# Attention scores in both branches: split-operand layout of queries and keys, key loads, and paired half-height matmuls

A Trainium2 kernel in Tile, reviewed for correctness before it was run.

## The reference

~~~python
import jax, jax.numpy as jnp
from jax import lax
import numpy as np
D_MODEL = 1024
BATCH = 1
SEQ = 2048
DEPTH = 1
GRID_W = 64
HEAD_DIM = 64
A_HEADS = D_MODEL // (2 * HEAD_DIM)
A_KV_HEADS = A_HEADS // 4
A_WINDOW = 128
A_BLOCK = 128
B_HEADS = D_MODEL // (2 * HEAD_DIM)
B_KH_MAX = 8
B_KW = 16
D_FF = 4 * D_MODEL
EPS = 1e-6
A_WIDTH = A_HEADS * HEAD_DIM
A_KV_WIDTH = A_KV_HEADS * HEAD_DIM
B_WIDTH = B_HEADS * HEAD_DIM
IN_WIDTH = A_WIDTH + 2 * A_KV_WIDTH + 3 * B_WIDTH + 2 * D_MODEL
kernel_name = "hybrid_window_gqa_natten_gated_encoder"
def rms_norm(x, g):
    xf = x.astype(jnp.float32)
    var = jnp.mean(xf * xf, axis=-1, keepdims=True)
    return (xf * lax.rsqrt(var + EPS)).astype(x.dtype) * g
def alibi_slopes(n):
    return 2.0 ** (-8.0 * jnp.arange(1, n + 1, dtype=jnp.float32) / n)
def windowed_gqa(q, k, v, sink):
    b, s, _, d = q.shape
    nb = s // A_BLOCK
    grp = A_HEADS // A_KV_HEADS
    qb = q.reshape(b, nb, A_BLOCK, A_KV_HEADS, grp, d)
    pad = ((0, 0), (A_BLOCK, A_BLOCK), (0, 0), (0, 0))
    kp = jnp.pad(k, pad)
    vp = jnp.pad(v, pad)
    slopes = alibi_slopes(A_HEADS).reshape(A_KV_HEADS, grp)
    sink_f = sink.astype(jnp.float32).reshape(A_KV_HEADS, grp)
    scale = d ** -0.5
    def block(i):
        qi = qb[:, i]
        ki = lax.dynamic_slice_in_dim(kp, i * A_BLOCK, 3 * A_BLOCK, axis=1)
        vi = lax.dynamic_slice_in_dim(vp, i * A_BLOCK, 3 * A_BLOCK, axis=1)
        q_pos = i * A_BLOCK + jnp.arange(A_BLOCK)
        k_pos = (i - 1) * A_BLOCK + jnp.arange(3 * A_BLOCK)
        dist = jnp.abs(q_pos[:, None] - k_pos[None, :])
        valid = (dist <= A_WINDOW) & (k_pos[None, :] >= 0) & (k_pos[None, :] < s)
        sc = jnp.einsum('bqkgd,bskd->bkgqs', qi, ki).astype(jnp.float32) * scale
        sc = sc - slopes[:, :, None, None] * dist.astype(jnp.float32)
        sc = jnp.where(valid, sc, -jnp.inf)
        sink_col = jnp.broadcast_to(sink_f[None, :, :, None, None], sc.shape[:-1] + (1,))
        p = jax.nn.softmax(jnp.concatenate([sc, sink_col], axis=-1), axis=-1)[..., :-1]
        return jnp.einsum('bkgqs,bskd->bqkgd', p.astype(v.dtype), vi)
    out = lax.map(block, jnp.arange(nb))
    return jnp.moveaxis(out, 0, 1).reshape(b, s, A_WIDTH)
def neighborhood_attn(q, k, v, rpb):
    b, s, h, d = q.shape
    rows = s // GRID_W
    kh = min(B_KH_MAX, rows)
    qg = q.reshape(b, rows, GRID_W, h, d)
    kg = k.reshape(b, rows, GRID_W, h, d)
    vg = v.reshape(b, rows, GRID_W, h, d)
    cols = jnp.arange(GRID_W)
    col_start = jnp.clip(cols - B_KW // 2, 0, GRID_W - B_KW)
    col_idx = col_start[:, None] + jnp.arange(B_KW)[None, :]
    dc = col_idx - cols[:, None] + (B_KW - 1)
    rpb_f = rpb.astype(jnp.float32)
    scale = d ** -0.5
    def row(r):
        r0 = jnp.clip(r - kh // 2, 0, rows - kh)
        kr = lax.dynamic_slice_in_dim(kg, r0, kh, axis=1)
        vr = lax.dynamic_slice_in_dim(vg, r0, kh, axis=1)
        kn = kr[:, :, col_idx]
        vn = vr[:, :, col_idx]
        qr = lax.dynamic_index_in_dim(qg, r, axis=1, keepdims=False)
        sc = jnp.einsum('bchd,brckhd->bhcrk', qr, kn).astype(jnp.float32) * scale
        dr = r0 + jnp.arange(kh) - r + (B_KH_MAX - 1)
        bias = rpb_f[:, dr[:, None, None], dc[None, :, :]]
        sc = sc + jnp.transpose(bias, (0, 2, 1, 3))[None]
        p = jax.nn.softmax(sc.reshape(b, h, GRID_W, kh * B_KW), axis=-1)
        p = p.reshape(b, h, GRID_W, kh, B_KW).astype(v.dtype)
        return jnp.einsum('bhcrk,brckhd->bchd', p, vn)
    out = lax.map(row, jnp.arange(rows))
    return jnp.moveaxis(out, 0, 1).reshape(b, s, B_WIDTH)
def setup_inputs(seed: int = 0) -> dict:
    key = jax.random.key(seed)
    ks = jax.random.split(key, 14)
    f32 = jnp.float32
    def nrm(k, shape, scale):
        return jax.random.normal(k, shape, f32) * scale
    return {
        "x": nrm(ks[0], (BATCH, SEQ, D_MODEL), 1.0),
        "norm_mix": 1.0 + nrm(ks[1], (DEPTH, D_MODEL), 0.02),
        "w_in": nrm(ks[2], (DEPTH, D_MODEL, IN_WIDTH), D_MODEL ** -0.5),
        "b_gate": nrm(ks[3], (DEPTH, 2 * D_MODEL), 0.01),
        "sink": nrm(ks[4], (DEPTH, A_HEADS), 0.5),
        "rpb": nrm(ks[5], (DEPTH, B_HEADS, 2 * B_KH_MAX - 1, 2 * B_KW - 1), 0.1),
        "w_proj_a": nrm(ks[6], (DEPTH, A_WIDTH, D_MODEL), A_WIDTH ** -0.5),
        "w_proj_b": nrm(ks[7], (DEPTH, B_WIDTH, D_MODEL), B_WIDTH ** -0.5),
        "w_out": nrm(ks[8], (DEPTH, D_MODEL, D_MODEL), D_MODEL ** -0.5),
        "norm_mlp": 1.0 + nrm(ks[9], (DEPTH, D_MODEL), 0.02),
        "w_up": nrm(ks[10], (DEPTH, D_MODEL, D_FF), D_MODEL ** -0.5),
        "w_down": nrm(ks[11], (DEPTH, D_FF, D_MODEL), D_FF ** -0.5),
        "norm_final": 1.0 + nrm(ks[12], (D_MODEL,), 0.02),
    }
def reference(x, norm_mix, w_in, b_gate, sink, rpb, w_proj_a, w_proj_b, w_out,
              norm_mlp, w_up, w_down, norm_final):
    b, s, _ = x.shape
    sizes = [A_WIDTH, A_KV_WIDTH, A_KV_WIDTH, B_WIDTH, B_WIDTH, B_WIDTH, D_MODEL, D_MODEL]
    offsets = [int(o) for o in np.cumsum(sizes)[:-1]]
    for l in range(DEPTH):
        h = rms_norm(x, norm_mix[l])
        z = h @ w_in[l]
        q_a, k_a, v_a, q_b, k_b, v_b, g_a, g_b = jnp.split(z, offsets, axis=-1)
        y_a = windowed_gqa(q_a.reshape(b, s, A_HEADS, HEAD_DIM),
                           k_a.reshape(b, s, A_KV_HEADS, HEAD_DIM),
                           v_a.reshape(b, s, A_KV_HEADS, HEAD_DIM), sink[l])
        y_b = neighborhood_attn(q_b.reshape(b, s, B_HEADS, HEAD_DIM),
                                k_b.reshape(b, s, B_HEADS, HEAD_DIM),
                                v_b.reshape(b, s, B_HEADS, HEAD_DIM), rpb[l])
        gates = jax.nn.sigmoid((jnp.concatenate([g_a, g_b], axis=-1) + b_gate[l])
                               .astype(jnp.float32)).astype(x.dtype)
        merged = (gates[..., :D_MODEL] * (y_a @ w_proj_a[l])
                  + gates[..., D_MODEL:] * (y_b @ w_proj_b[l]))
        x = x + merged @ w_out[l]
        h2 = rms_norm(x, norm_mlp[l])
        x = x + jnp.square(jax.nn.relu(h2 @ w_up[l])) @ w_down[l]
    return rms_norm(x, norm_final)
_drawn_inputs = setup_inputs
def setup_inputs(seed=0):
    import zlib
    import numpy as np
    out = dict(_drawn_inputs(seed))
    spreads = {}
    factors = {'norm_mix': 8.0,
     'b_gate': 39.19,
     'sink': 8.0,
     'rpb': 6.998,
     'norm_mlp': 9.203,
     'norm_final': 8.252}
    for name, (base, spread) in spreads.items():
        noise = np.random.default_rng([zlib.crc32(name.encode()), seed]).standard_normal(out[name].shape)
        drawn = base * np.exp(spread * noise) if base else spread * noise
        out[name] = __import__('jax').numpy.asarray(drawn.astype(out[name].dtype))
    for name, factor in factors.items():
        out[name] = (out[name] * factor).astype(out[name].dtype)
    return out
~~~

## The kernel before

This version passed the check below.

Parts that the change does not touch are left out, as marked.

~~~python
from contextlib import ExitStack, nullcontext
import concourse.bass as bass
import concourse.tile as tile
from concourse import mybir
from concourse.masks import make_identity
from concourse._compat import with_exitstack
F32 = mybir.dt.float32
F32R = mybir.dt.float32r
AF = mybir.ActivationFunctionType
ALU = mybir.AluOpType
PSUM = bass.MemoryType.PSUM
DRAM = bass.MemoryType.DRAM
D = 1024
S = 2048
HD = 64
AH = 8
BH = 8
FF = 4096
EPS = 1e-6
P = 128
KC = D // P
NB = 4
BT = 512
ROWS = 32
GW = 64
NEG = -1.0e30
O_QA, O_KA, O_VA, O_QB, O_KB, O_VB, O_GA, O_GB = 0, 512, 640, 768, 1280, 1792, 2304, 3328
B_R0 = [0, 4, 12, 20]
B_NR = [12, 16, 16, 12]
B_C0 = [0, 8, 24, 40]
B_W = [24, 32, 32, 24]
B_USE = [(0, 1), (0, 2), (0, 2), (1, 2), (1, 2), (2, 2), (2, 2), (3, 1)]
T_ROWS = 26
T_RO = 12
T_COFF = [8, 8, 8, 15]
T_W = [24, 32, 32, 24]
JT = [0, 1, 1, 2]
IT = [0, 1, 1, 2]
def bias_layout():
    off, at = {}, 0
    start = []
    for j in (0, 1, 3):
        start.append(at)
        for i in (0, 1, 3):
            off[(JT[j], IT[i])] = at - start[-1]
            at += B_NR[i] * B_W[j]
        start.append(at)
    return off, start, at
def host_constants():
# ... lines 50 to 57 left out
    for j in (0, 1, 3):
        for i in (0, 1, 3):
            r = 8 * i + np.arange(8)[::-1]
            c = 16 * j + np.arange(16)[::-1]
            kr = B_R0[i] + np.arange(B_NR[i])
            kc = B_C0[j] + np.arange(B_W[j])
            rs = np.clip(r - 4, 0, ROWS - 8)
            cs = np.clip(c - 8, 0, GW - 16)
            okr = (kr[None] >= rs[:, None]) & (kr[None] < rs[:, None] + 8)
            okc = (kc[None] >= cs[:, None]) & (kc[None] < cs[:, None] + 16)
            ok = okr[:, None, :, None] & okc[None, :, None, :]
            n = B_NR[i] * B_W[j]
            ok = ok.reshape(128, B_NR[i] // 4, 4, B_W[j]).transpose(0, 1, 3, 2)
            mb[:, at : at + n] = np.where(ok.reshape(128, n), np.float32(0), np.float32(NEG))
            at += n
    return da, mb
@with_exitstack
def encoder_layer(ctx, tc, x, norm_mix, w_in, b_gate, sink, rpb, w_pa, w_pb, w_out,
                  norm_mlp, w_up, w_down, norm_final, dist_a, mask_b, out):
    nc = tc.nc
    V, A, G, PE, SY = nc.vector, nc.scalar, nc.gpsimd, nc.tensor, nc.sync
    def pool(name, side=None, space=None, stack=None):
# ... lines 80 to 84 left out
        return (stack or ctx).enter_context(tc.tile_pool(name=name, bufs=1, **kw))
# ... lines 86 to 92 left out
    def psum(tag, bufs):
        n_ps[0] += 1
        return pps[tag].tile([P, 512], F32, tag=tag, bufs=bufs, name=f"{tag}_{n_ps[0]}")
    n_t = [0]
    def T(pl, shape, dt, tag, bufs):
        n_t[0] += 1
        pl = pl[tag] if isinstance(pl, dict) else pl
        return pl.tile(shape, dt, tag=tag, bufs=bufs, name=f"{tag}_{n_t[0]}")
    ident = cp.tile([P, P], F32, name="ident")
    make_identity(nc, ident)
    g_mix = cp.tile([P, KC], F32, name="g_mix")
    bg = cp.tile([P, 24], F32, name="bg")
    sink_t = cp.tile([P, AH], F32, name="sink_t")
    power = cr.tile([P, 1], F32, name="power")
    G.memset(power, -0.5)
    warm = cp.tile([P, 1], F32, name="warm")
# ... lines 109 to 115 left out
    qs_a = [[dp.tile([P, 4, 8, P], F32, name=f"qs_a{g}{m}") for m in range(2)] for g in range(2)]
    ks_a = [dp.tile([2, P, S // 2], F32, name=f"ks_a{m}") for m in range(2)]
    vs_a = [dp.tile([2, P, 8, P], F32, name=f"vs_a{m}") for m in range(2)]
    qs_b = [dp.tile([2, P, 4, 4, P], F32, name=f"qs_b{t}") for t in range(4)]
    ks_b = [dp.tile([2, P, S], F32, name=f"ks_b{t}") for t in range(4)]
    vs_b = [dp.tile([4 * GW, 4, 512], F32, name=f"vs_b{t}") for t in range(4)]
    h1d = [dp.tile([D, BT], F32, name=f"h1d{b}") for b in range(2)]
    zg = [[dp.tile([2, D, BT], F32, name=f"zg{b}")] for b in range(NB)]
    y_a = [dp.tile([256, S], F32, name=f"y_a{g}") for g in range(2)]
    y_b = [dp.tile([P, S], F32, name=f"y_b{t}") for t in range(4)]
    x2d = [dp.tile([BT, D], F32, name=f"x2d{b}") for b in range(NB)]
    tabs = [dp.tile([BH, T_ROWS * w], F32, name=f"tab{n}") for n, w in enumerate((24, 32, 24))]
    pending = []
    def put(dst, src):
        pending.append((dst, src))
    def flush(keep=0, queue=A):
        while len(pending) > keep:
# ... lines 133 to 151 left out
    def mm3(ps, lh, ll, rh, rl, first, last):
        PE.matmul(ps, lh, rh, start=first, stop=False)
        PE.matmul(ps, lh, rl, start=False, stop=False)
        PE.matmul(ps, ll, rh, start=False, stop=last)
    def feature_tile(ps, hl, pages):
        hi, lo = pages
        for k in range(KC):
            mm3(ps, hl[:, 0, k, :], hl[:, 1, k, :], hi[k // 4][:, k % 4, :], lo[k // 4][:, k % 4, :],
                k == 0, k == KC - 1)
    last_dma = [None]
# ... lines 162 to 165 left out
    def rstd_shared(pl, t):
# ... lines 167 to 175 left out
        return r
    def rstd_of(pl, t, jp=None, mean=False):
        st = T(pl, [P, 4], F32, "st", 4)
        junk = T(pl if jp is None else jp, [P, 512], F32, "junk", 1)
# ... lines 180 to 186 left out
        return r
    def normalised(pl, tiles, jp=None, by_scalar=False):
        for t in tiles:
            if by_scalar:
                A.activation(t, t, AF.Copy, scale=rstd_of(pl, t, jp, True))
            else:
                V.tensor_scalar(t, t, rstd_of(pl, t, jp), float(D) ** 0.5, ALU.mult, ALU.mult)
# ... lines 194 to 214 left out
    def turned(ps, tiles, k):
        for t in range(4):
            PE.transpose(ps[:, t * P : (t + 1) * P], tiles[t][:, k * P : (k + 1) * P], ident)
    def add(eng, out, a, b, op=ALU.add):
        return eng.tensor_tensor(out=out, in0=a, in1=b, op=op).ins
    def split(src, hi, lo, eng):
        A.copy(hi, src)
        return eng.tensor_tensor(out=lo, in0=src, in1=hi.bitcast(F32), op=ALU.subtract).ins
    def mm3s(ps, lh, ll, rh, rl, first, last):
        PE.matmul(ps, lh, rh, start=first, stop=False, skip_group_check=True)
        PE.matmul(ps, lh, rl, start=False, stop=False, skip_group_check=True)
        PE.matmul(ps, ll, rh, start=False, stop=last, skip_group_check=True)
    def halves(t):
        return t[:, 0:2], t[:, 2:4]
# ... lines 229 to 231 left out
    PAGE = [P, 4, BT]
# ... lines 233 to 240 left out
    def zbank(pl, bufs=1):
        n_ps[0] += 1
        return pl.tile([P, 512], F32, tag="b", bufs=bufs, name=f"zb_{n_ps[0]}")
# ... lines 244 to 275 left out
    ORDER = (1, 2, 5, 6, 7, 4, 3)
    def in_weights(c, w):
        return [row_half(c, w, p) for p in range(2)]
    def left_parts(src, w, eng):
        hl = in_whl()[:, :, :, 0:w]
        last_part[0] = split(src, hl[:, 0], hl[:, 1], eng)
        return hl
    last_part, last_low = [None], [None]
    def in_left(ws, w, skip=(), behind=None):
        a11, a21 = ws[0][:, :, 0:w], ws[0][:, :, w : 2 * w]
        a12, a22 = ws[1][:, :, 0:w], ws[1][:, :, w : 2 * w]
        def parts(src, eng):
            return left_parts(src, w, eng)
        s1, s2 = None, None
        for n in ORDER:
            if n in skip:
                continue
            with tc.issue_after(behind[0]) if behind else nullcontext():
                if n == 5:
                    s1 = in_sum()[:, :, 0:w]
                    add(V, s1, a21, a22)
                elif n == 6:
                    add(V, a21, a11, a21, ALU.subtract)
                    s2 = in_sum()[:, :, 0:w]
                    add(V, s2, a22, a21, ALU.subtract)
                elif n == 3:
                    add(V, a12, a12, s2, ALU.subtract)
            yield parts({1: a11, 2: a12, 5: s1, 6: s2, 7: a21, 4: a22, 3: a12}[n], V)
    def v_parts(col, b, vt, p2, v2):
        for t in range(4):
            PE.transpose(p2[:, t * P : (t + 1) * P], vt[:, t * P : (t + 1) * P], ident)
        if col == O_VA:
            vv = v2.rearrange("p (e t z d) -> p e t z d", e=2, t=4, z=2)
            p2v = p2.rearrange("p (t e d) -> p e t d", t=4, e=2)
            dst = vs_a[b // 2].rearrange("e p c d -> p e (c d)")[:, :, b % 2 * BT : (b % 2 + 1) * BT]
            out = [(dst, v2.rearrange("p (e d) -> p e d", e=2))]
        else:
            vv = v2.rearrange("p (r e c z d) -> p r e c z d", r=2, e=2, c=2, z=2)
            p2v = p2.rearrange("p (c r e d) -> p r e c d", c=2, r=2, e=2)
            dst = vs_b[(col - O_VB) // P].rearrange("(x r s) b f -> x r s b f", r=2, s=2)
            out = [(dst[:, :, i, b], v2[i * GW : (i + 1) * GW].rearrange("p (r f) -> p r f", r=2)) for i in range(2)]
        z = 3 if col == O_VA else 4
        hi, lo = (vv[(slice(None),) * z + (n,)] for n in range(2))
        A.copy(hi.bitcast(F32R), p2v)
        V.tensor_tensor(out=lo.bitcast(F32R), in0=p2v, in1=hi, op=ALU.subtract)
        return out
    def qk_parts(col, b, src, t2):
        th, tl = t2[:, 0], t2[:, 1]
        if O_QB <= col < O_VB:
            if col < O_KB:
                pv = src.rearrange("p (r j c) -> p j r c", r=8, j=4)
                hv, hr, lr = (flipped(t) for t in (th, th.bitcast(F32R), tl.bitcast(F32R)))
            else:
                pv = src.rearrange("p (q r x) -> p q r x", q=2, r=4)
                hv, hr, lr = (t.rearrange("p (q x r) -> p q r x", q=2, r=4)
                              for t in (th, th.bitcast(F32R), tl.bitcast(F32R)))
            A.copy(hr, pv)
            V.tensor_tensor(out=lr, in0=pv, in1=hv, op=ALU.subtract)
        else:
            scale = 1.0 if col == O_KA else 0.125
            A.activation(th.bitcast(F32R), src, AF.Copy, scale=scale)
            last_low[0] = V.scalar_tensor_tensor(out=tl.bitcast(F32R), in0=src, scalar=scale, in1=th,
                                                 op0=ALU.mult, op1=ALU.subtract).ins
        parts = [(e, t2[e * 64 : e * 64 + 64]) for e in range(2)]
        if col < O_KA:
            dst, h = qs_a[col // 256][b // 2], col // P % 2 * 2
            dst = dst.rearrange("(z p) h i q -> p z h (i q)", z=2)
            return [(dst[:, :, h + e, b % 2 * BT : (b % 2 + 1) * BT], t) for e, t in parts]
        if O_QB <= col < O_KB:
            dst = qs_b[(col - O_QB) // P]
            return [(dst[e].rearrange("(z p) b j q -> p z b (j q)", z=2)[:, :, b], t) for e, t in parts]
        dst, o = (ks_a[b // 2], b % 2 * BT) if col == O_KA else (ks_b[(col - O_KB) // P], b * BT)
        return [(dst[e].rearrange("(z p) t -> p z t", z=2)[:, :, o : o + BT], t) for e, t in parts]
    def is_v(col):
        return col == O_VA or O_VB <= col < O_GA
    def in_result(col, b, src, in_psum):
        if col < O_VB and col != O_VA:
            for dst, t in qk_parts(col, b, src, in_e()):
                SY.dma_start(dst, t)
            return
        if in_psum:
            t = in_e()[:, 0]
            A.copy(t, src)
            src = t
        if is_v(col):
            for dst, t in v_parts(col, b, src, zbank(tpool, 2), in_v2[-1]()):
                SY.dma_start(dst, t)
        else:
            f = (col - O_GA) // P
            SY.dma_start(zg[b][0][f // 8, (f % 8) * P : (f % 8 + 1) * P, :], src)
    def in_quad(c, w, lf, right, ybanks=ypool, zbanks=zpool):
        na = w // P
        x, y, z = [None] * 2, [None] * 2, [None] * 2
        c1, u2, c22 = [None] * 2, [None] * 2, [None] * 2
        for n in ORDER:
            hl, (rh, rl) = next(lf), right[n]
            for a in range(na):
                if n == 1:
                    x[a] = zbank(xpool[a])
                elif n == 5:
                    z[a] = zbank(zbanks[a])
                elif n == 6:
                    y[a] = zbank(ybanks[a])
                ps = {1: x, 2: x, 5: z, 3: z, 6: y, 7: y, 4: y}[n][a]
                at = slice(a * P, (a + 1) * P)
                for k in range(4):
                    mm3s(ps, hl[:, 0, k, at], hl[:, 1, k, at], rh[:, k], rl[:, k], k == 0 and n in (1, 5, 6), k == 3)
                first, second = c + a * P, c + w + a * P
                if n == 1:
                    c1[a] = in_c()
                    A.copy(c1[a], ps)
                elif n == 2:
                    in_result(first, 0, ps, True)
                elif n == 6:
                    u2[a] = in_c()
                    add(V, u2[a], ps, c1[a])
                elif n == 7:
                    c22[a] = in_c()
                    add(V, c22[a], ps, c1[a])
                    add(V, c22[a], z[a], c22[a])
                    in_result(second, 1, c22[a], False)
                elif n == 4:
                    add(V, c1[a], ps, c1[a])
                    in_result(second, 0, c1[a], False)
                elif n == 3:
                    add(V, u2[a], ps, u2[a])
                    in_result(first, 1, u2[a], False)
            yield
    def scaled(out, ps, k):
        A.activation(out, ps, AF.Copy, scale=g_mix[:, k : k + 1])
    def scaled_less(out, ps, k, t):
        return V.scalar_tensor_tensor(out=out, in0=ps, scalar=g_mix[:, k : k + 1], in1=t, op0=ALU.mult,
                                      op1=ALU.subtract)
    QUADS = [(O_KA, P), (O_QA, 256), (O_QB, 256), (O_KB, 256), (O_VB, 256)]
# ... lines 410 to 446 left out
    def operands2():
        while True:
            yield ops2.pop(0)
    quad2 = in_quad(*QUADS[2], operands2(), right)
# ... lines 451 to 514 left out
    for q in range(2, len(QUADS)):
# ... lines 516 to 524 left out
        if q in (5, 6):
            b = q - 3
            xt = x_tiles(xp, b, 3)
            normalised(xp, xt, Junk(), by_scalar=True)
        ops2.extend(lf if q == 2 else ())
        for n, _ in enumerate(quad2 if q == 2 else in_quad(*QUADS[q], iter(lf), right)):
# ... lines 531 to 538 left out
    s_h = ExitStack()
    hpl = [pool(f"hT{n}", side="left", stack=s_h) for n in range(4)]
    s_a = ExitStack()
    ap_ = pools(s_a, "left", ("ka1", "va1", "qa", "sta", "sa", "ya", "dist", "ph", "pl", "biasa1"), "a")
    ap_.update(pools(s_a, "right", ("biasa0", "va0", "ka0"), "a"))
    hp = {}
    def h_pages(b):
        hi, lo = [], []
        for p in range(2):
            h, l = (T(hpl[2 * (b - 2) + p], PAGE, F32R, "hT", 2) for _ in range(2))
            for n, (hh, ll) in enumerate(zip(halves(h), halves(l))):
                raw = T(wp, [P, KC, P], F32, "raw", 3).rearrange("p (k a) c -> p k (a c)", k=2)
                r = p * BT + n * 256
                SY.dma_start(raw, h1d[b - 2][r : r + 256, :].rearrange("(k p) t -> p k t", p=P))
                for k in range(2):
                    gain = g_mix[:, p * 4 + n * 2 + k : p * 4 + n * 2 + k + 1]
                    A.activation(hh[:, k], raw[:, k], AF.Copy, scale=gain)
                    V.scalar_tensor_tensor(out=ll[:, k], in0=raw[:, k], scalar=gain, in1=hh[:, k].bitcast(F32),
                                           op0=ALU.mult, op1=ALU.subtract)
            hi.append(h)
            lo.append(l)
        hp[b] = hi, lo
    h_pages(2)
    def qk_tile(col, scale, tiled=False):
        raw = load_slice([(cols(w_in[0], col), KC)])
        yield
        hl = split_slice(raw, V if col == O_KA else G)
        yield
        for b in (2, 3):
            ps = psum("mm", 2)
            feature_tile(ps, hl, hp[b])
            out = qk_parts(col, b, ps, T(wp, [P, 2, BT], F32, "z", 3))
            for dst, t in out:
                SY.dma_start(dst, t)
            yield
    def v_tile(col):
        raw = load_slice([(cols(w_in[0], col), KC)])
        yield
        hl = split_slice(raw, V if col == O_VA else G)
        yield
        for b in (2, 3):
            ps = psum("mm", 2)
            feature_tile(ps, hl, hp[b])
            vt = T(wp, [P, 2, BT], F32, "z", 3)[:, 0]
            A.copy(vt, ps)
            out = v_parts(col, b, vt, psum("mm", 2), T(wp, [P, 2, BT], F32, "z", 3).rearrange("p a b -> p (a b)"))
            for dst, t in out:
                SY.dma_start(dst, t)
            yield
    dist = T(ap_, [P, 384], F32, "dist", 1)
    SY.dma_start(dist, dist_a)
    bias_a = [None] * 2
    def make_bias_a(g):
        t = T(ap_, [P, 4, 384], F32, f"biasa{g}", 1)
        for h in range(4):
            G.tensor_scalar(t[:, h], dist, 2.0 ** -(4 * g + h + 1), 1.0, ALU.mult, ALU.mult)
        bias_a[g] = t
    done, began, shares = [], [], []
    kas = [T(ap_, [P, 2, S], F32R, f"ka{g}", 1) for g in range(2)]
    vas = [T(ap_, [P, 16, P], F32R, f"va{g}", 1) for g in range(2)]
    def load_kv(g, m, behind=None):
        k, kd = kas[g][:, :, m * (S // 2) : (m + 1) * (S // 2)], ks_a[m][g]
        with tc.issue_after(behind) if behind else nullcontext():
            SY.dma_start(k[:, 0].bitcast(F32), kd)
            SY.dma_start(k[0:64, 1].bitcast(F32), kd[64:128])
            SY.dma_start(k[64:128, 1].bitcast(F32), kd[0:64])
            SY.dma_start(vas[g][:, 8 * m : 8 * m + 8].bitcast(F32), vs_a[m][g])
    def attn_a(g, i):
        c0, c1 = (1 if i == 0 else 0), (2 if i == 15 else 3)
        lo, hi = c0 * P, c1 * P
        n = hi - lo
        if bias_a[g] is None:
            with tc.issue_after(shares[2]):
                make_bias_a(g)
        base = (i - 1) * P
        q = T(ap_, [P, 4, P], F32R, "qa", 3)
        began.append(SY.dma_start(q.bitcast(F32), qs_a[g][i // 8][:, :, i % 8]).ins)
        ka, v = kas[g], vas[g]
        s = T(ap_, [P, 4, 384], F32, "sa", 4)
        st = T(ap_, [P, 8, 4], F32, "sta", 8)
        mx, nm, sm, es, ri = (st[:, k, :] for k in range(5))
        for h in range(4):
            ps = psum("s", 3)
            PE.matmul(ps[:, :n], q[:, h, :], ka[:, 0, base + lo : base + hi], start=True, stop=False)
            PE.matmul(ps[:, :n], q[:, h, :], ka[:, 1, base + lo : base + hi], start=False, stop=True)
            V.tensor_tensor_reduce(out=s[:, h, lo:hi], in0=ps[:, :n], in1=bias_a[g][:, h, lo:hi], scale=1.0,
                                   scalar=sink_t[:, 4 * g + h : 4 * g + h + 1], op0=ALU.add, op1=ALU.max,
                                   accum_out=mx[:, h : h + 1])
        A.activation(nm, mx, AF.Copy, scale=-1.0)
        V.tensor_tensor(out=es, in0=sink_t[:, 4 * g : 4 * g + 4], in1=mx, op=ALU.subtract)
        A.activation(es, es, AF.Exp)
        for h in range(4):
            A.activation(s[:, h, lo:hi], s[:, h, lo:hi], AF.Exp, bias=nm[:, h : h + 1], accum_out=sm[:, h : h + 1])
        V.tensor_tensor(out=sm, in0=sm, in1=es, op=ALU.add)
        V.reciprocal(ri, sm)
        for h in range(4):
            share = G.tensor_scalar(s[:, h, lo:hi], s[:, h, lo:hi], ri[:, h : h + 1], 1.0, ALU.mult, ALU.mult)
        shares.append(share.ins)
        yield
        po = psum("av", 1)
        for c in range(c0, c1):
            pt = psum("pt", 2)
            for h in range(4):
                PE.transpose(pt[:, h * P : (h + 1) * P], s[:, h, c * P : (c + 1) * P], ident)
            ph = T(ap_, [P, 512], F32R, "ph", 3)
            pl = T(ap_, [P, 512], F32R, "pl", 3)
            A.copy(ph, pt)
            V.tensor_tensor(out=pl, in0=pt, in1=ph.bitcast(F32), op=ALU.subtract)
            PE.matmul(po, v[:, i - 1 + c, :], ph, start=c == c0, stop=False)
            last = PE.matmul(po, v[:, i - 1 + c, :], pl, start=False, stop=c == c1 - 1).ins
        done.append(last)
        t = T(ap_, [64, 512], F32, "ya", 2)
        A.copy(t, po[64:128, :])
        V.tensor_tensor(out=t, in0=po[0:64, :], in1=t, op=ALU.add)
        flush(queue=SY)
        put(y_a[g].rearrange("(h d) t -> d h t", d=64)[:, :, i * P : (i + 1) * P],
            t.rearrange("d (h q) -> d h q", h=4))
    def chain(gens):
        for k, g in enumerate(gens):
            if k + 2 < len(gens):
                next(gens[k + 2])
            if 0 < k < len(gens) - 1:
                next(gens[k + 1])
            yield from g
    def drive(units, live, last, ahead=2):
        for u in units:
            next(u)
            live.append(u)
            if len(live) > ahead:
                next(live.pop(0), None)
        while last and live:
            next(live.pop(0), None)
    def paced(filler, pieces, total, lag):
        for n in pieces:
            at = min(n * 32 // total - lag, 31)
            with tc.issue_after(done[at]) if at >= 0 else nullcontext():
                next(filler, None)
    def gate_tile(f, blocks):
        raw = load_slice([(cols(w_in[0], O_GA + f * P), KC)])
        yield
        hl = split_slice(raw)
        yield
        for b in blocks:
            ps = psum("mm", 2)
            feature_tile(ps, hl, hp[b])
            z = T(wp, [P, 2, BT], F32, "z", 3)[:, 0]
            A.copy(z, ps)
            A.dma_start(zg[b][0][f // 8, (f % 8) * P : (f % 8 + 1) * P, :], z)
            yield
    dense = [qk_tile(O_KA, 1.0), v_tile(O_VA)]
    dense += [qk_tile(O_QA + t * P, 0.125) for t in range(4)]
    for t in range(4):
        dense.append(qk_tile(O_KB + t * P, 0.125))
        dense.append(qk_tile(O_QB + t * P, 1.0, tiled=True))
        dense.append(v_tile(O_VB + t * P))
    dense += [gate_tile(f, (2, 3)) for f in range(16)]
    for n in (0, 0, 1):
        next(dense[n])
    h_pages(3)
    next(dense[1])
    fill = chain(dense)
    make_bias_a(1)
    live = []
    for g in (1, 0):
        load_kv(g, 0)
    drive((attn_a(g, i) for g in (1, 0) for i in range(7)), live, False)
    paced(fill, range(12), 24, 3)
    flush(queue=SY)
    for g in range(2):
        load_kv(g, 1, began[8 + 3 * g])
    drive((attn_a(g, i) for g in range(2) for i in range(7, 16)), live, True)
    paced(fill, range(12, 24), 24, 3)
    del done[:]
    flush(queue=SY)
    s_a.close()
    s_b = ExitStack()
    bp = pools(s_b, "right", ("masks", "kb0", "qb0", "braw0", "biass0", "stb", "biass1", "qb1", "qb2", "biasl", "braw1", "kb1"), "b")
    bp.update(pools(s_b, "left", ("sb0", "sb1", "sb2", "vb0", "vb1", "vb2", "phb", "plb", "yb"), "b"))
    boff, bstart, btotal = bias_layout()
    last_exp, last_parts, n_raw, n_short = [None], [None], [0], [0]
    yb = T(bp, [P, BT], F32, "yb", 1)
    masks = T(bp, [P, btotal], F32, "masks", 1)
    with tc.issue_after(began[20]):
        SY.dma_start(masks, mask_b)
    jstart = {0: bstart[0], 1: bstart[2], 2: bstart[4]}
    def make_bias_b(h, jt):
        j = (0, 1, 3)[jt]
        w = B_W[j]
        t = T(bp, [P, 1280 if jt == 1 else 1024], F32, "biasl" if jt == 1 else f"biass{n_short[0] % 2}", 1)[:, : 40 * w]
        n_short[0] += jt != 1
        raw = T(bp, [P, 512], F32, f"braw{(n_raw[0] + 1) % 2 if n_raw[0] > 1 else 0}", 1)[:, : 16 * w]
        n_raw[0] += 1
        first = h * T_ROWS * w + (T_RO - 11) * w + (B_C0[j] - 16 * j - 15 + T_COFF[j])
        src = bass.AP(tabs[jt].tensor, tabs[jt].offset + first, [[w, 8], [1, 16], [1, 16 * w]])
        with tc.issue_after(began[20]):
            SY.dma_start(raw, src)
        for i in (0, 1, 3):
            n = B_NR[i] * w
            o = boff[(jt, IT[i])]
            at = (B_R0[i] - 8 * i + 4) * w
            out, mask, rows = t[:, o : o + n], masks[:, jstart[jt] + o : jstart[jt] + o + n], raw[:, at : at + n]
            G.tensor_tensor(out=out.rearrange("p (q x r) -> p q x r", x=w, r=4),
                            in0=rows.rearrange("p (q r x) -> p q x r", x=w, r=4),
                            in1=mask.rearrange("p (q x r) -> p q x r", x=w, r=4), op=ALU.add)
        return t
    def load_k(h):
        k = T(bp, [P, 2, S], F32R, f"kb{h % 2}", 1)
        kd = ks_b[h // 2][h % 2]
        SY.dma_start(k[:, 0].bitcast(F32), kd)
        SY.dma_start(k[0:64, 1].bitcast(F32), kd[64:128])
        SY.dma_start(k[64:128, 1].bitcast(F32), kd[0:64])
        return k
    def attn_b(n_u, h, j, k, bias):
        e, t = h % 2, h // 2
        w, jt = B_W[j], JT[j]
        kp = 4 * w
        q = T(bp, [P, 4, P], F32R, f"qb{n_u % 3}", 1)
        SY.dma_start(q.bitcast(F32), qs_b[t][e][:, :, j])
        yield
        v = T(bp, [P, 8, P], F32R, f"vb{n_u % 3}", 1)
        SY.dma_start(v[: 4 * w].rearrange("p (b c) d -> p b (c d)", b=4).bitcast(F32),
                     vs_b[t][4 * B_C0[j] : 4 * (B_C0[j] + w), :, e * 256 : e * 256 + 256])
        st = T(bp, [P, 4, 4], F32, "stb", 8)
        mx, nm, sm, ri = (st[:, n, :] for n in range(4))
        kv = k.rearrange("p z (q f) -> p z q f", q=8)
        s = []
        for i in range(4):
            n = B_NR[i] * w
            ps = psum("s", 3)
            for z in range(2):
                PE.matmul(ps[:, :n], q[:, i, :],
                          kv[:, z, B_R0[i] // 4 : (B_R0[i] + B_NR[i]) // 4, 4 * B_C0[j] : 4 * (B_C0[j] + w)],
                          start=z == 0, stop=z == 1)
            o = boff[(jt, IT[i])]
            si = T(bp, [P, 512], F32, f"sb{n_u % 3}", 4)
            V.tensor_tensor_reduce(out=si[:, :n], in0=ps[:, :n], in1=bias[:, o : o + n], scale=1.0, scalar=-3.0e38,
                                   op0=ALU.add, op1=ALU.max, accum_out=mx[:, i : i + 1])
            s.append(si)
        A.activation(nm, mx, AF.Copy, scale=-0.125)
        for i in range(4):
            n = B_NR[i] * w
            last_exp[0] = A.activation(s[i][:, :n], s[i][:, :n], AF.Exp, bias=nm[:, i : i + 1], scale=0.125,
                                       accum_out=sm[:, i : i + 1]).ins
        V.reciprocal(ri, sm)
        for i in range(4):
            n = B_NR[i] * w
            G.tensor_scalar(s[i][:, :n], s[i][:, :n], ri[:, i : i + 1], 1.0, ALU.mult, ALU.mult)
        yield
        flush(queue=SY)
        po = psum("av", 1)
        first = True
        for pair in range(4):
            pt = psum("pt", 2)
            at, pieces = 0, []
            for c in (2 * pair, 2 * pair + 1):
                i0, ni = B_USE[c]
                for i in range(i0, i0 + ni):
                    rr = (4 * c - B_R0[i]) * w
                    PE.transpose(pt[:kp, at + (i - i0) * P : at + (i - i0 + 1) * P], s[i][:, rr : rr + kp], ident)
                pieces.append((c, i0, ni, at))
                at += ni * P
            ph = T(bp, [P, 512], F32R, "phb", 3)
            pl = T(bp, [P, 512], F32R, "plb", 3)
            last_parts[0] = (A.copy(ph[:kp, :at], pt[:kp, :at]).ins,
                             V.tensor_tensor(out=pl[:kp, :at], in0=pt[:kp, :at], in1=ph[:kp, :at].bitcast(F32),
                                             op=ALU.subtract).ins)
            if pair == 0:
                pieces.reverse()
            for c, i0, ni, o in pieces:
                for z, src in enumerate((ph, pl)):
                    last = PE.matmul(po[:, i0 * P : (i0 + ni) * P], v[:kp, c, :],
                              src[:kp, o : o + ni * P], start=first, stop=(c == 7 and z == 1),
                              skip_group_check=True).ins
                    first = False
        done.append(last)
        at = n_u % 2 * 64
        y = yb[at : at + 64]
        A.copy(y, po[64 - at : 128 - at, :])
        V.tensor_tensor(out=y, in0=po[at : at + 64, :], in1=y, op=ALU.add)
        put(y_b[t].rearrange("(e d) (i j t) -> e d i j t", e=2, i=4, j=4)[e, :, :, j, :],
            y.rearrange("d (i t) -> d i t", i=4))
    def all_b():
        for h in range(BH):
            k = load_k(h)
            for n, j in enumerate((0, 3, 1, 2) if h == 0 else range(4)):
                if j != 2:
                    bias = make_bias_b(h, JT[j])
                u = attn_b(4 * h + n, h, j, k, bias)
                next(u)
                yield u
    def ahead_of(units, n):
        ready = []
        for u in units:
            ready.append(u)
            if len(ready) > n:
                yield ready.pop(0)
        yield from ready
    units = ahead_of(all_b(), 1)
    drive((next(units) for _ in range(15)), live, False)
    paced(fill, range(20), 38, 4)
    flush(queue=SY)
    drive(units, live, True)
    flush(queue=SY)
    s_b.close()
# ... lines 843 to 870 left out
    h2d = [dp.tile([D, BT], F32, name=f"h2d{b}") for b in range(NB)]
# ... lines 872 to 879 left out
    class Unused:
        def tile(self, *a, **k):
            return psum("av", 1)
    wo = []
    def load_wo(n):
# ... lines 885 to 894 left out
    def bank():
        n_b[0] += 1
        return pms[(n_b[0] - 1) % 8].tile([P, 512], F32, tag="b", bufs=1, name=f"b_{n_b[0]}")
    ats = [None] + [[dp.tile([P, 2, BT], F32, name=f"at{n}_{k}") for k in range(16)] for n in range(1, 8)]
# ... lines 899 to 945 left out
    h2s_d = {n: dp.tile([BT, BT], F32, name=f"h2sum{n}") for n in (5, 6, 7, 4)}
    h2p_d = {n: [dp.tile([BT, BT], F32, name=f"h2part{n}{z}") for z in range(2)] for n in (1, 5)}
    stored = [None]
    def parts_ahead(n):
        src = h2d[2] if n == 1 else h2s_d[n]
        for k in range(4):
            lo, hi = up_rings["chunk"](), up_rings["chunk"]()
            with tc.issue_after(stored[0]) if k == 0 and stored[0] else nullcontext():
                SY.dma_start(lo, src[k * P : (k + 1) * P, :])
            yield
            A.copy(hi.bitcast(F32R), lo)
            V.tensor_tensor(out=lo.bitcast(F32R), in0=lo, in1=hi, op=ALU.subtract)
            for z, t in enumerate((hi, lo)):
                SY.dma_start(h2p_d[n][z][k * P : (k + 1) * P, :], t)
    def with_gain(t, k):
# ... lines 961 to 976 left out
    def up_right(m):
# ... lines 978 to 981 left out
        def parts(n, src):
            hi, lo = up_page[n](), up_page[n]()
            for s, h, l in zip(halves(src), halves(hi), halves(lo)):
                last = split(s, h, l, V)
            right[n] = (hi, lo)
            page_done[0] = last
        def less(out, a, c):
# ... lines 989 to 1038 left out
    def up_quad(m, q, lf, right, spread):
# ... lines 1040 to 1045 left out
        for n in (1, 5, 6, 2, 7, 4, 3):
            hl, (rh, rl) = lf[n], right[n]
            last = None
            for a in range(2):
# ... lines 1050 to 1055 left out
                ps = {1: x, 2: x, 5: z, 3: z, 6: y, 7: y, 4: y}[n][a]
                at = slice(a * P, (a + 1) * P)
                for k in range(4):
                    mm3s(ps, hl[:, 0, k, at], hl[:, 1, k, at], rh[:, k], rl[:, k], k == 0 and n in (1, 5, 6), k == 3)
# ... lines 1060 to 1114 left out
    for b in range(NB):
# ... lines 1116 to 1119 left out
        def gated(f, n):
            if n == 0:
                hls[f] = slice_of([(cols(w_pa[0], f * P), 4), (cols(w_pb[0], f * P), 4)], V)
            hl = hls[f]
            ps = psum("mm" if n == 0 else "s", 2 if n == 0 else 3)
            for c in range(4):
                mm3(ps, hl[:, 0, 4 * n + c, :], hl[:, 1, 4 * n + c, :], yh[n][:, c], yl[n][:, c], c == 0, c == 3)
# ... lines 1127 to 1154 left out
        for t in range(4):
# ... lines 1156 to 1161 left out
            for c in range(2):
                xc = xt[:, c * BT : (c + 1) * BT]
                ps = psum("pt", 2)
                for k in range(KC):
                    mm3(ps, mh[:, k, t * P : (t + 1) * P], ml[:, k, t * P : (t + 1) * P],
# ... lines 1167 to 1213 left out
    X, Y, Z, W = ([r() for _ in range(8)] for r in rows)
    SY.dma_start(gf, bcast(norm_final, D))
    G.tensor_scalar(gf, gf, float(D) ** 0.5, 1.0, ALU.mult, ALU.mult)
    def left(n, k, part=None):
        raw, hl = da(), dah()
        use = slice(0, 2) if part is None else slice(part, part + 1)
        SY.dma_start(raw[:, use], ats[n][k][:, use])
        split(raw[:, use], hl[:, 0, use], hl[:, 1, use], V)
# ... lines 1222 to 1313 left out
    for n in (1, 6, 2, 7, 5, 3, 4):
        for group in ((range(8),) if n != 4 else (range(4), range(4, 8))):
# ... lines 1316 to 1323 left out
            def products(t, k):
                at = slice((t % 4) * P, (t % 4 + 1) * P)
                mm3s(banks[t], lf[:, 0, t // 4, at], lf[:, 1, t // 4, at], rt[:, 0], rt[:, 1], k == 0 and not loaded, k == 15)
            last = []
# ... lines 1328 to 1351 left out
_INS = ["x", "norm_mix", "w_in", "b_gate", "sink", "rpb", "w_proj_a", "w_proj_b", "w_out",
        "norm_mlp", "w_up", "w_down", "norm_final"]
_OUTS = [((1, 2048, 1024), "float32")]
def kernel(**inputs):
# ... lines 1356 to 1359 left out
    from concourse.bass_utils import run_bass_kernel_spmd as _run
    nc = _bacc.Bacc("TRN2", target_bir_lowering=False, num_devices=1, dynamic_dma_scratch_size=1024)
    arrays, args = {}, []
    named = [(n, _np.ascontiguousarray(inputs[n])) for n in _INS]
    named += list(zip(("dist_a", "mask_b"), host_constants()))
    for name, a in named:
        arrays[f"in_{name}_dram"] = a
        args.append(nc.dram_tensor(f"in_{name}_dram", a.shape, _mybir.dt.from_np(a.dtype), kind="ExternalInput").ap())
    for i, (shape, dtype) in enumerate(_OUTS):
        dt = _mybir.dt.from_np(_np.dtype(dtype))
        args.append(nc.dram_tensor(f"out_{i}_dram", shape, dt, kind="ExternalOutput").ap())
    with _tile.TileContext(nc, schedule_with_timeline_sim=True) as tc:
        encoder_layer(tc, *args)
    r = _run(nc, [arrays], core_ids=[0])
# ... lines 1374 to 1376 left out
~~~

## The change

The score product of each split query and key drops from four partial products to three, leaving out the low-by-low term as `mm3` already does. Both partition halves of the key tile now hold the same data, with the high part in plane 0 and the low part in plane 1. One full-height matmul then gives (high + low) query by high key, and a 64-row matmul adds high query by low key. Odd heads in branch A and odd row blocks in branch B store their query halves swapped, so the two 64-row matmuls of a pair use different row halves of the array, write different PSUM banks and can overlap.

~~~diff
--- before.py
+++ after.py
@@ -336,15 +336,22 @@
             A.activation(th.bitcast(F32R), src, AF.Copy, scale=scale)
             last_low[0] = V.scalar_tensor_tensor(out=tl.bitcast(F32R), in0=src, scalar=scale, in1=th,
                                                  op0=ALU.mult, op1=ALU.subtract).ins
         parts = [(e, t2[e * 64 : e * 64 + 64]) for e in range(2)]
+        def placed(dst, t, turn):
+            return [(dst[:, 1 - z], t[:, z]) for z in range(2)] if turn else [(dst, t)]
+        out = []
         if col < O_KA:
             dst, h = qs_a[col // 256][b // 2], col // P % 2 * 2
             dst = dst.rearrange("(z p) h i q -> p z h (i q)", z=2)
-            return [(dst[:, :, h + e, b % 2 * BT : (b % 2 + 1) * BT], t) for e, t in parts]
+            for e, t in parts:
+                out += placed(dst[:, :, h + e, b % 2 * BT : (b % 2 + 1) * BT], t, e == 1)
+            return out
         if O_QB <= col < O_KB:
             dst = qs_b[(col - O_QB) // P]
-            return [(dst[e].rearrange("(z p) b j q -> p z b (j q)", z=2)[:, :, b], t) for e, t in parts]
+            for e, t in parts:
+                out += placed(dst[e].rearrange("(z p) b j q -> p z b (j q)", z=2)[:, :, b], t, b % 2 == 1)
+            return out
         dst, o = (ks_a[b // 2], b % 2 * BT) if col == O_KA else (ks_b[(col - O_KB) // P], b * BT)
         return [(dst[e].rearrange("(z p) t -> p z t", z=2)[:, :, o : o + BT], t) for e, t in parts]
     def is_v(col):
         return col == O_VA or O_VB <= col < O_GA
@@ -598,11 +605,10 @@
     vas = [T(ap_, [P, 16, P], F32R, f"va{g}", 1) for g in range(2)]
     def load_kv(g, m, behind=None):
         k, kd = kas[g][:, :, m * (S // 2) : (m + 1) * (S // 2)], ks_a[m][g]
         with tc.issue_after(behind) if behind else nullcontext():
-            SY.dma_start(k[:, 0].bitcast(F32), kd)
-            SY.dma_start(k[0:64, 1].bitcast(F32), kd[64:128])
-            SY.dma_start(k[64:128, 1].bitcast(F32), kd[0:64])
+            for e in range(2):
+                SY.dma_start(k[64 * e : 64 * e + 64].bitcast(F32), kd.rearrange("(z p) t -> p z t", z=2))
             SY.dma_start(vas[g][:, 8 * m : 8 * m + 8].bitcast(F32), vs_a[m][g])
     def attn_a(g, i):
         c0, c1 = (1 if i == 0 else 0), (2 if i == 15 else 3)
         lo, hi = c0 * P, c1 * P
@@ -616,12 +622,18 @@
         ka, v = kas[g], vas[g]
         s = T(ap_, [P, 4, 384], F32, "sa", 4)
         st = T(ap_, [P, 8, 4], F32, "sta", 8)
         mx, nm, sm, es, ri = (st[:, k, :] for k in range(5))
+        scores = {}
         for h in range(4):
-            ps = psum("s", 3)
-            PE.matmul(ps[:, :n], q[:, h, :], ka[:, 0, base + lo : base + hi], start=True, stop=False)
-            PE.matmul(ps[:, :n], q[:, h, :], ka[:, 1, base + lo : base + hi], start=False, stop=True)
+            if h % 2 == 0:
+                for e in range(2):
+                    scores[h + e] = psum("s", 3)
+                    PE.matmul(scores[h + e][:, :n], q[:, h + e, :], ka[:, 0, base + lo : base + hi], start=True, stop=False)
+                for e in range(2):
+                    at = slice(64 * e, 64 * e + 64)
+                    PE.matmul(scores[h + e][:, :n], q[at, h + e, :], ka[at, 1, base + lo : base + hi], start=False, stop=True)
+            ps = scores[h]
             V.tensor_tensor_reduce(out=s[:, h, lo:hi], in0=ps[:, :n], in1=bias_a[g][:, h, lo:hi], scale=1.0,
                                    scalar=sink_t[:, 4 * g + h : 4 * g + h + 1], op0=ALU.add, op1=ALU.max,
                                    accum_out=mx[:, h : h + 1])
         A.activation(nm, mx, AF.Copy, scale=-1.0)
@@ -743,11 +755,10 @@
         return t
     def load_k(h):
         k = T(bp, [P, 2, S], F32R, f"kb{h % 2}", 1)
         kd = ks_b[h // 2][h % 2]
-        SY.dma_start(k[:, 0].bitcast(F32), kd)
-        SY.dma_start(k[0:64, 1].bitcast(F32), kd[64:128])
-        SY.dma_start(k[64:128, 1].bitcast(F32), kd[0:64])
+        for e in range(2):
+            SY.dma_start(k[64 * e : 64 * e + 64].bitcast(F32), kd.rearrange("(z p) t -> p z t", z=2))
         return k
     def attn_b(n_u, h, j, k, bias):
         e, t = h % 2, h // 2
         w, jt = B_W[j], JT[j]
@@ -761,15 +772,23 @@
         st = T(bp, [P, 4, 4], F32, "stb", 8)
         mx, nm, sm, ri = (st[:, n, :] for n in range(4))
         kv = k.rearrange("p z (q f) -> p z q f", q=8)
         s = []
+        scores = {}
+        def keys(at, z, i):
+            return kv[at, z, B_R0[i] // 4 : (B_R0[i] + B_NR[i]) // 4, 4 * B_C0[j] : 4 * (B_C0[j] + w)]
         for i in range(4):
             n = B_NR[i] * w
-            ps = psum("s", 3)
-            for z in range(2):
-                PE.matmul(ps[:, :n], q[:, i, :],
-                          kv[:, z, B_R0[i] // 4 : (B_R0[i] + B_NR[i]) // 4, 4 * B_C0[j] : 4 * (B_C0[j] + w)],
-                          start=z == 0, stop=z == 1)
+            if i % 2 == 0:
+                for e in range(2):
+                    scores[i + e] = psum("s", 3)
+                    PE.matmul(scores[i + e][:, : B_NR[i + e] * w], q[:, i + e, :], keys(slice(0, P), 0, i + e),
+                              start=True, stop=False)
+                for e in range(2):
+                    at = slice(64 * e, 64 * e + 64)
+                    PE.matmul(scores[i + e][:, : B_NR[i + e] * w], q[at, i + e, :], keys(at, 1, i + e),
+                              start=False, stop=True)
+            ps = scores[i]
             o = boff[(jt, IT[i])]
             si = T(bp, [P, 512], F32, f"sb{n_u % 3}", 4)
             V.tensor_tensor_reduce(out=si[:, :n], in0=ps[:, :n], in1=bias[:, o : o + n], scale=1.0, scalar=-3.0e38,
                                    op0=ALU.add, op1=ALU.max, accum_out=mx[:, i : i + 1])
~~~

## The check

The check is the build for the chip, then a run in the instruction-level simulator with its race detector on. The run must end, and the outputs must be finite and agree with the reference within bounds. The ways it can end:

A. it passes
B. a data race: two accesses to the same memory (SBUF, PSUM or DRAM) that nothing orders, a PSUM bank conflict among them
C. a semaphore race: a wait that different increments can meet, or an increment or clear that is not ordered with a wait and can change what the wait sees
D. deadlock or hang: instructions wait on each other for ever, whether the build finds the cycle, the simulator stops, or the run times out
E. NaN or inf turns up in an output or on the way
F. wrong values: finite, but they differ from the reference by more than the check allows
G. a read of memory that was never written or still holds another tile's data, or an access out of bounds
H. the build refuses the kernel: no space, an operand or instruction that the hardware rules do not allow, or a check of the builder such as low-precision accumulation
I. the chip stops the program with an error

## The review, before the run

**Query layout, branch A.** `placed(..., e == 1)` writes `dst[:, 1 - z]` from `t[:, z]`, both [64, 512]. Odd heads therefore hold the low part in partitions 0–63 and the high part in 64–127. `attn_a` reads `q[at, h + e, :]` with `at = slice(64 * e, 64 * e + 64)`, and h is even there, so it picks the high part in both cases. Safe.

**Query layout, branch B.** The turn follows `b % 2 == 1`, and b is the axis that `attn_b` indexes with i. The consumer uses `q[at, i + e, :]` with i even, so the parities agree. Blocks 0 and 1 (`in_result`) and blocks 2 and 3 (`qk_tile`) all go through `qk_parts`. Safe.

**Keys.** `kd.rearrange("(z p) t -> p z t", z=2)` is [64, 2, t], loaded once into each partition half. Plane 0 is high and plane 1 is low in all 128 partitions. The full matmul gives qh·kh + ql·kh in either query order, and the half matmul gives qh·kl. Every byte of the key tile is written.

**Numerics.** Only ql·kl is lost, as in `mm3`, which the passing version already used. Negligible.

**PSUM banks.** A pair holds two of the three "s" banks. The third score takes the free bank and the fourth waits for the `tensor_tensor_reduce` of the first, which depends on nothing later. No slot cycle. The Trainium skill's page "PSUM — Partial Sum Buffer" warns against different row tiles writing one bank together. Here the two 64-row matmuls go to `scores[h]` and `scores[h + 1]`, which are different banks. `start=True` covers the same columns and all 128 output partitions that the second matmul accumulates on, so the written-bits are right.

**Operand rules.** K = 64 at base partition 0 or 64 is a legal row-tile position on the skill's "TensorE: Matmul & The Clock Gate" page. A float32r refusal is possible, but nothing shown supports one.

**Ordering.** DRAM tiles, staging tiles and the extra DMAs are all tracked by Tile. There are no hand-written counts.

**Names in `attn_b`: the least trusted place.** The function begins with `e, t = h % 2, h // 2`. The new score loop runs `for e in range(2):` twice per pair as plain statements in the same generator scope, so after the loop e is 1 for every head.

The load of v, which uses `e * 256`, comes before the loop and still sees the right value. The store at the end comes after it:

`put(y_b[t].rearrange("(e d) (i j t) -> e d i j t", e=2, i=4, j=4)[e, :, :, j, :], ...)`

For h = 0, 2, 4, 6 this should address index 0 but now addresses index 1. There are 32 units (8 heads × 4 j) and 32 distinct slabs of [64, 4, 128]. After the change, 16 slabs are written twice, with the odd head landing over the even one, and 16 are never written.

The unwritten slabs are rows 0–63 of all four `y_b` tiles: 4 × 64 × 2048 fp32 values, or 2 MiB of DRAM. The helper `keys` takes `at` as a parameter and does not restore e. `attn_a` also loops over e, but it has no other use of that name.

**Consequence.** No other writer of `y_b` is visible. The projection in `gated(f, 1)` contracts over `yh[n][:, c]` and `yl[n][:, c]` with 128 rows per chunk, and half of those rows come from the unwritten part. The simulator holds NaN there. Unless a check stops it at that read, the DMA brings it into SBUF, the high/low split passes it on, and one NaN row poisons every output of the contraction. Gates, residual and final norm would then carry it to the output.

The overlapping stores of even and odd heads touch one DRAM tile, so Tile orders them and a race report is unlikely. The build sees a tile that is partly written, so it has no clear reason to object. The root is a read of unwritten memory, and the first visible sign should be NaN. If that DRAM happened to hold finite data, the values would simply be wrong.

Chances: A 3%, B 2%, C 1%, D 2%, E 53%, F 8%, G 27%, H 3%, I 1%.

Forecast: E.

## The result

The version produced NaN or inf.

~~~text
NonfiniteError: y_b0_104 has 32768 nan elements, 50%
~~~

## The repair

A later version passed the same check. Against the failing version:

~~~diff
--- before.py
+++ after.py
@@ -773,25 +773,25 @@
         mx, nm, sm, ri = (st[:, n, :] for n in range(4))
         kv = k.rearrange("p z (q f) -> p z q f", q=8)
         s = []
         scores = {}
         def keys(at, z, i):
             return kv[at, z, B_R0[i] // 4 : (B_R0[i] + B_NR[i]) // 4, 4 * B_C0[j] : 4 * (B_C0[j] + w)]
         for i in range(4):
             n = B_NR[i] * w
             if i % 2 == 0:
-                for e in range(2):
-                    scores[i + e] = psum("s", 3)
-                    PE.matmul(scores[i + e][:, : B_NR[i + e] * w], q[:, i + e, :], keys(slice(0, P), 0, i + e),
+                for x in range(2):
+                    scores[i + x] = psum("s", 3)
+                    PE.matmul(scores[i + x][:, : B_NR[i + x] * w], q[:, i + x, :], keys(slice(0, P), 0, i + x),
                               start=True, stop=False)
-                for e in range(2):
-                    at = slice(64 * e, 64 * e + 64)
-                    PE.matmul(scores[i + e][:, : B_NR[i + e] * w], q[at, i + e, :], keys(at, 1, i + e),
+                for x in range(2):
+                    at = slice(64 * x, 64 * x + 64)
+                    PE.matmul(scores[i + x][:, : B_NR[i + x] * w], q[at, i + x, :], keys(at, 1, i + x),
                               start=False, stop=True)
             ps = scores[i]
             o = boff[(jt, IT[i])]
             si = T(bp, [P, 512], F32, f"sb{n_u % 3}", 4)
             V.tensor_tensor_reduce(out=si[:, :n], in0=ps[:, :n], in1=bias[:, o : o + n], scale=1.0, scalar=-3.0e38,
                                    op0=ALU.add, op1=ALU.max, accum_out=mx[:, i : i + 1])
             s.append(si)
         A.activation(nm, mx, AF.Copy, scale=-0.125)
         for i in range(4):
~~~

## Why

The fault is a reused name in `attn_b`. The generator begins with `e, t = h % 2, h // 2`, so `e` says which half of `y_b[t]` belongs to the head. The new score loop contains two plain statements `for e in range(2):` in that same scope. A Python loop variable keeps its last value, so after the first pair of row blocks `e` is 1 for every head.

The lines that run before the loop still see the right value: the q load uses `qs_b[t][e]` and the v load uses `e * 256`. The line that runs after it does not:

`put(y_b[t].rearrange("(e d) (i j t) -> e d i j t", e=2, i=4, j=4)[e, :, :, j, :], ...)`

The index `[e, ...]` is evaluated when `put` is called, at the end of the unit, and it is then always 1. The `pending` queue plays no part. For heads 0, 2, 4 and 6 the result goes to rows 64–127 of `y_b[t]` instead of rows 0–63. The odd head of the same `t`, whose units come later, writes those same rows. Every unit still has a store, so no count is off, but rows 0–63 of all four `y_b` tiles have no writer among the lines printed.

The message fits this arithmetic. `y_b[0]` is created by `dp.tile([P, S], F32, name=f"y_b{t}")` and holds 128 × 2048 = 262144 values. The tool counts 32768 NaN as 50%, so, taking the 50% as exact, it looked at 65536 values, which is the size of a [128, 512] block, one `BT` of tokens. Half of that is 64 rows × 512 columns = 32768. The view `(i j t)` puts all four j inside one block i of 512 columns, and none of the four was stored for the even head, so the whole 64-row half of the block is unwritten. The simulator fills unwritten memory with NaN.

The repair renames `e` to `x` in both score loops of `attn_b`. Both renames are needed, because either loop alone leaves its variable at 1. With `x`, `e` keeps `h % 2` until the store, and each head writes its own rows. This cures the cause and does not merely quiet the check: the previously missing half now has a writer. `x` also names the kernel's input in the enclosing function, but in `attn_b` it becomes a local that nothing else there uses.

The passing run leaves the rest of the change untouched, so these lines have nothing to do with the failure: `placed` and the swapped query halves, the two loads per key tile in `load_kv` and `load_k`, the helper `keys`, and the paired matmuls with 64-row operands. `attn_a` still loops over `e` and passes, since it has no other use of that name.

The evidence does not settle which instruction made the tool look at `y_b0`. The lines that read `y_b` are among those left out, and the suffix `_104` is not explained by anything printed. The agreement with a [128, 512] block is by size and by the 50%.

## On a chip

Yes, it would do harm: the even heads' results never reach rows 0–63 of `y_b`, so the later projection would take whatever those DRAM bytes hold and the output would be wrong. This rests on the code alone; no chip run is shown, and what unwritten DRAM holds on a chip is stated nowhere here.

## The review in hindsight

The review was right in cause and letter. The deciding step was to follow the old name past the new loop: "The new score loop runs `for e in range(2):` twice per pair as plain statements in the same generator scope, so after the loop e is 1 for every head." It then sorted the uses of `e` into those before the loop and those after it. It also counted which slabs of `y_b` lose their writer, and its rows 0–63 of each tile match the tool's 50%.

It described the NaN passing through the split and the projection to the output. The tool's message names `y_b0` itself and not the output, so that part of the chain is not needed to explain it. Its doubt about a possible refusal of the 64-row float32r operands is closed by the repaired version, which keeps them and passes.

## What to carry to other kernels

When a change adds a loop to a long Python function or generator, check the loop variable against every name the function already binds, and look for uses of that name after the loop. A clobbered index can leave every instruction and every store count in place while half of the destination loses its writer. List the destination slabs per unit and confirm each is written exactly once. When the simulator reports NaN, turn its count and percentage into a shape, since that can point to rows nobody wrote.
